# A change to a kernel

A Trainium2 kernel in raw Bass. Each change is traced through the code before it is run; then its result is given, and at the end why.

## The inputs

From the reference program:

~~~python
D_MODEL = 1024
BATCH = 1
SEQ = 512
DEPTH = 1
PLE_DIM = 256
NSA_HEADS = 8
NSA_KV_GROUPS = 2
NSA_REP = NSA_HEADS // NSA_KV_GROUPS
NSA_HEAD_DIM = 64
NSA_WIDTH = NSA_HEADS * NSA_HEAD_DIM
CMP_BLOCK = 32
CMP_STRIDE = 16
SEL_BLOCK = 64
N_SEL = 16
WINDOW = 512
SEL_Q_CHUNK = 16
MLA_HEADS = 8
Q_LORA = 256
KV_LORA = 128
QK_NOPE = 64
QK_ROPE = 32
V_DIM = 64
MLA_WIDTH = MLA_HEADS * V_DIM
ROPE_THETA = 10000.0
MAX_POS_OFFSET = 4096
D_FF = 2816
CONV_WIDTH = 3
Q_BLOCK = 128
EPS = 1e-6
NEG = -1e30
BIG = 1e9
IN_SIZES = (NSA_WIDTH, 6 * NSA_KV_GROUPS * NSA_HEAD_DIM, 3 * NSA_HEADS, Q_LORA, KV_LORA, QK_ROPE, 2 * D_MODEL)
N_IN = NSA_WIDTH + 6 * NSA_KV_GROUPS * NSA_HEAD_DIM + 3 * NSA_HEADS + Q_LORA + KV_LORA + QK_ROPE + 2 * D_MODEL
DEPTH_2 = 2
CHUNK = 64
N_A = DEPTH_2 // 2
N_B = DEPTH_2 - N_A
HGRN_EXPAND = 128
HGRN_HEADS = D_MODEL // 128
HGRN_FDIM = HGRN_HEADS * HGRN_EXPAND
HGRN_VDIM = D_MODEL // HGRN_HEADS
DIFF_HEADS = D_MODEL // 128
REL_BUCKETS = 32
def setup_inputs(seed=0):
    out = dict(first_inputs(seed))
    for name, value in second_inputs(seed + 1).items():
        if name != "x":
            out[name + "_2"] = value
    return out
def setup_inputs(seed=0):
    import zlib
    import numpy as np
    out = dict(_drawn_inputs(seed))
    spreads = {}
    factors = {'nsa_pos_k': 7.295,
     'nsa_ck_b1': 23.104,
     'nsa_cv_b1': 3.869,
     'mla_g_q': 3.298,
     'b_conv': 3.005,
     'b_norm_pre_2': 5.26,
     'b_norm_post_2': 2.934,
     'b_subln_2': 3.035}
    for name, (base, spread) in spreads.items():
        noise = np.random.default_rng([zlib.crc32(name.encode()), seed]).standard_normal(out[name].shape)
        drawn = base * np.exp(spread * noise) if base else spread * noise
        out[name] = jnp.asarray(drawn.astype(out[name].dtype))
    for name, factor in factors.items():
        out[name] = (out[name] * factor).astype(out[name].dtype)
    return out
~~~

## The kernel

This version passes the check below. Parts that the changes do not touch are left out, as marked.

~~~python
import math
from contextlib import ExitStack
import numpy as np
import concourse.bass as bass
from concourse import mybir
F32 = mybir.dt.float32
F32R = mybir.dt.float32r
I32 = mybir.dt.int32
U8 = mybir.dt.uint8
ALU = mybir.AluOpType
ACT = mybir.ActivationFunctionType
AX_X = mybir.AxisListType.X
P = 128
T, D = 512, 1024
TT = T // P
KD = D // P
# ... lines 17 to 20 left out
CMP_L, CMP_S = 32, 16
# ... lines 22 to 28 left out
NTOK = 3 * NH + QL + KVL + ROPE
O_MERGE = O_TOK + NTOK
FF = 2816
NFF = FF // P
# ... lines 33 to 36 left out
NFF2 = FF2 // P
LEVELS = (1, 2, 4, 8, 16, 32, 64)
HW2 = T // 2
BUCKETS, MAXDIST = 32, 128
LAM_INIT = 0.8 - 0.6 * math.exp(-0.3 * 1)
N_ROWS = 17
RAW, SLOT, HL = 2, 2048, 3
WHOLE = ("w_uq", "w_ukv")
BRANCHES = ("br_nsa", "br_mla")
# ... lines 46 to 51 stand in the diff
TRI = 1280
def rel_segments():
    half = BUCKETS // 2
    exact = half // 2
# ... lines 56 to 70 left out
def weight_slots(t):
    slots = []
    def add(name, i, *parts):
        slots.append((name, i, parts))
# ... lines 75 to 82 left out
    def blocks(name, w, b, i0=0):
# ... lines 84 to 142 left out
    for name in ("kq0",) + DENSE_KV:
# ... lines 144 to 146 left out
        else:
            for i in range(2):
                add(name, i, *[(lambda s, j=j: s.rearrange("p (k j c) -> p k j c", k=KD, j=2)[:, :, j, :],
                                w[:, (2 * p + i) * P:(2 * p + i + 1) * P].rearrange("(k p) c -> p k c", p=P))
                               for j, w in enumerate((t["w_kv_2"], t["b_w_q_2"][0]))])
    blocks4("d_out", t["b_w_out_2"][0])
    cols8("up1", t["mlp_w_up_2"][1], 0, FF2)
    rows2("down1", t["mlp_w_down_2"][1], NFF2)
    return slots
GROUPS = [("kv01", 2, "act"), ("q", 4, "act"), ("kv24", 2, "act"), ("kv35", 4, "vec"), ("tok", 4, "vec"),
# ... lines 157 to 164 stand in the diff
        out[name] = (at, reader, by[reader])
        at += n
        by[reader] += n
    return out
GT = group_table()
# ... lines 170 to 172 left out
NEXT = ("kv01", "up", "ple_gate", "qf0", "up0", "kq0", "up1")
# ... lines 174 to 185 left out
NORMS = ("mix", "ffn", "raw", "hgrn", "mlp0", "kvq", "mlp1")
ROWS = {"w_o": KD, "down": NFF, "ple_gate": KD, "h_out": KD, "down0": NFF2, "d_out": KD, "down1": NFF2}
BORDERS = {"w_o": "up", "down": "ple_gate", "h_out": "up0", "down0": "kq0", "d_out": "up1"}
EARLY = ("w_o", "down", "down0", "down1")
UNITS_NSA, UNITS_MLA, UNITS_DIFF = 2 * NH, MH, 2 * HH
TOKEN_MAJOR = ("kv35",)
TOKEN_BLOCKS = ("tok", "hi0", "hi1", "hg0", "hg1", "dv0", "dv1")
# ... lines 193 to 198 stand in the diff
    with ExitStack() as ctx:
        ctx.enter_context(nc.allow_non_contiguous_dma(reason="a few hundred biases and positions, once"))
        def sb(name, shape, dt=F32):
            return ctx.enter_context(nc.sbuf_tensor(name, shape, dt))
        def sem(name):
            return ctx.enter_context(nc.semaphore(name))
        bank = [ctx.enter_context(nc.psum_tensor(f"bank{i}", [P, 512], F32)) for i in range(8)]
        X_ = sb("X", [P, TT, D + 8])
        X = X_[:, :, 0:D]
        BIG = sb("BIG", [P, 8 * 2048 + 32])
        with ExitStack() as first:
            def sb1(name, shape):
                return first.enter_context(nc.sbuf_tensor(name, shape, F32))
            HT = sb1("HT", [P, KD, T])
            GM = sb1("GM", [P, 8192])
            PB = sb1("PB", [P, 5 * TRI])
            sb1("raw_below", [P, RAW * SLOT])
            turnbuf = sb1("turnbuf", [P, HL * 2 * D])
        HXh = sb("HXh", [P, KD, T], F32R)
        HX2h = sb("HX2h", [P, KD, T], F32R)
        HXl = sb("HXl", [P, KD, T], F32R)
        HX2l = sb("HX2l", [P, KD, T], F32R)
        PT = sb("pb_rest", [P, 5 * TRI - KD * T], F32R)
        raw = sb("raw", [P, RAW, SLOT])
        WHL = sb("WHL", [P, HL, 2, D], F32R)
        GB = sb("GB", [P, D])
# ... lines 225 to 256 left out
        uT = big(0, 8 * 2048).rearrange("p (f t) -> p f t", t=T)
# ... lines 258 to 294 left out
        def prob(p, x, qt):
# ... lines 296 to 299 left out
            at = 2 * ((p - 1 if 1 < p < P_MLA else p % P_MLA) % 3) + x
# ... lines 301 to 318 left out
        SC, TURN, OUT = (bank[5], bank[7]), bank[1], bank[3]
# ... lines 320 to 345 left out
        C_GQ, C_GKV, C_BCONV = 56, 58, 59
        NROW = 2 * FF // P
        C_CONV = C_BCONV + NROW
        CUT = 3 * NROW // 2
# ... lines 350 to 355 left out
        small_in, lam_in, mix_in, rows_in, pos_in, p_in, sub_in, head_gain_in = (sem(s) for s in (
            "small_in", "lam_in", "mix_in", "rows_in", "pos_in", "p_in", "sub_in", "head_gain_in"))
        ring_full = [sem(f"ring_full{i}") for i in range(RAW)]
        ring_used = sem("ring_used")
        consts = sem("consts")
        pool_chain, vec_chain, act_chain = sem("pool_chain"), sem("vec_chain"), sem("act_chain")
        cols_psum, cols_ready = sem("cols_psum"), sem("cols_ready")
        ss_ready, rstd_ready, xn_ready = sem("ss_ready"), sem("rstd_ready"), sem("xn_ready")
        tp_full, ht_act, ht_vec = sem("tp_full"), sem("ht_act"), sem("ht_vec")
        gates_late = sem("gates_late")
        y_full, y_half, yss_ready, yr_ready = sem("y_full"), sem("y_half"), sem("yss_ready"), sem("yr_ready")
        t_full, x_ready, gain_in = sem("t_full"), sem("x_ready"), sem("gain_in")
        ps_full = sem("ps_full")
        w_hi, w_lo, x_hi, x_lo = sem("w_hi"), sem("w_lo"), sem("x_hi"), sem("x_lo")
        kx_ready, w_scaled = sem("kx_ready"), sem("w_scaled")
        ps_free = {"act": sem("ps_free_act"), "vec": sem("ps_free_vec")}
        mss_ready, mr_ready, mtok_ready = sem("mss_ready"), sem("mr_ready"), sem("mtok_ready")
        mct_psum, mct_ready = sem("mct_psum"), sem("mct_ready")
        trig_arg, trig_ready, gates_ready = sem("trig_arg"), sem("trig_ready"), sem("gates_ready")
        hid_psum, hid_ready, kvc_psum, kvc_ready = (sem(s) for s in ("hid_psum", "hid_ready", "kvc_psum", "kvc_ready"))
        cs_psum, cs_shift, cs_exp, cs_prob, pc_psum, pc_ready = (sem(s) for s in (
            "cs_psum", "cs_shift", "cs_exp", "cs_prob", "pc_psum", "pc_ready"))
        s_full, p_biased, p_exp, p_scaled = (sem(s) for s in ("s_full", "p_biased", "p_exp", "p_scaled"))
        pt_psum, pt_act, pt_vec, pv_done, o_evac = (sem(s) for s in ("pt_psum", "pt_act", "pt_vec", "pv_done", "o_evac"))
        mq_psum, mq_copied, mk_copied, mtok_done = (sem(s) for s in ("mq_psum", "mq_copied", "mk_copied", "mtok_done"))
        mt_psum, mt_evac = sem("mt_psum"), sem("mt_evac")
        conv_act, conv_vec, gelu_ready, u_ready = (sem(s) for s in ("conv_act", "conv_vec", "gelu_ready", "u_ready"))
        ps_free["conv"] = conv_vec
# ... lines 384 to 389 stand in the diff
        kst_psum, kst_ready, kvs_psum, state_ready = (sem(s) for s in ("kst_psum", "kst_ready", "kvs_psum", "state_ready"))
        ho_psum, ho_ss, ho_r, on_ready, ot_psum, ot_evac = (sem(s) for s in (
            "ho_psum", "ho_ss", "ho_r", "on_ready", "ot_psum", "ot_evac"))
        rel_out, rel_in, hgz = sem("rel_out"), [sem(f"rel_in{h}") for h in range(HH)], sem("hgz")
        br_hi, br_lo = sem("br_hi"), sem("br_lo")
        vec_lam, act_lam, merged = sem("vec_lam"), sem("act_lam"), sem("merged")
        stored, first_in, cmp_in = sem("stored"), sem("first_in"), [sem(f"cmp_in{j}") for j in range(2)]
        table_in, last_half = sem("table_in"), sem("last_half")
        slots = weight_slots(t)
        slot_at = {(name, i): n for n, (name, i, _) in enumerate(slots)}
        def place(n):
            return n % RAW
        full_after, added = [], [0] * RAW
        for n, (_, _, parts) in enumerate(slots):
            added[place(n)] += 16 * (len(parts) - (n == 0))
# ... lines 405 to 411 stand in the diff
        class Chain:
            def __init__(self, eng, s):
                self.eng, self.s, self.n = eng, s, 0
# ... lines 415 to 417 left out
            def settle(self):
                self.eng.wait_ge(self.s, self.n)
# ... lines 420 to 427 left out
        HALF_FREE = {"h_out": 6, "d_out": 11}
        slot_free, unit_free, n_used = [], [], 0
        outs = {"w_o": (y_full, 4), "down": (y_full, 8), "ple_gate": (gate_psum, 4), "h_out": (y_full, 16),
# ... lines 431 to 437 stand in the diff
                    elif name in HALF_FREE and 2 * i + j == KD // 2 - 1:
                        unit_free.append((y_half, HALF_FREE[name]))
                    elif name in outs and 2 * i + j == ROWS[name] - 1:
                        unit_free.append(outs[name])
                    elif name in BRANCHES and j == 1:
                        unit_free.append((ps_full, GT["br"][0] + 8 * i + (8 if name == "br_mla" else 4)))
                    elif name in BRANCHES:
                        n_used += 1
                        unit_free.append((ring_used, n_used))
                    elif name in outs or name in TOKEN_MAJOR and j == 0 or name in TOKEN_BLOCKS and (i % 2, j) != (1, 1):
                        n_used += 1
                        unit_free.append((ring_used, n_used))
                    elif name in TOKEN_MAJOR:
# ... lines 451 to 456 stand in the diff
            else:
                slot_free.append((mq_psum, TT))
        last = len(slots)
# ... lines 460 to 479 stand in the diff
            return None if ring_before[w] is None else unit_free[ring_before[w]]
# ... lines 481 to 486 stand in the diff
            if slots[n][0] in ROWS or slots[n][0] in TOKEN_MAJOR + TOKEN_BLOCKS + BRANCHES + ("q", "ple"):
                return s[:, j * D:(j + 1) * D], lambda part: split_buf(w, part)
            return s.rearrange("p (k a c) -> p k a c", k=KD, a=2)[:, :, j, :], \
                lambda part: split_buf(w, part).rearrange("p (k c) -> p k c", k=KD)
        def ht0(n):
            return 8 * n + 8 * sum(1 for h in HALVES if h < n)
        def ybank(tt, h, r=0):
# ... lines 494 to 510 left out
        block = ctx.enter_context(nc.Block())
        @block.sync
        def _(sp):
            def row_tables():
# ... lines 515 to 521 left out
                for j in range(3):
                    for lo, hi in ((j * NROW, min((j + 1) * NROW, CUT)), (max(j * NROW, CUT), (j + 1) * NROW)):
                        if lo >= hi:
                            continue
                        part, r0 = (1, lo) if lo < CUT else (2, lo - CUT)
# ... lines 527 to 557 left out
        def _(pool):
# ... lines 559 to 579 left out
            def scaled(u):
                n, j = units[unit_at["kq0", 0] + u]
                pool.wait_ge(ring_full[place(n)], full_after[n])
# ... lines 583 to 596 left out
            def map_stats(h):
                i = HH + h
                o = orr[:, i % 2, :]
                pool.wait_ge(ho_ss, 4 * (i + 1))
                pool.wait_ge(on_ready, i - 1)
                chain(g.tensor_scalar(oss[:, i % 2, :], oss[:, i % 2, :], 1.0 / P, EPS, ALU.mult, ALU.add))
                chain.settle()
# ... lines 604 to 609 stand in the diff
                    if r:
                        pool.wait_ge(x_ready, 4 * r)
                    y0 = yss[:, 2 * tt:2 * tt + 1]
                    if r == 2:
                        chain(g.tensor_scalar(yms[:, tt:tt + 1], y0, EPS, None, ALU.add))
                    else:
                        chain(g.tensor_scalar(yms[:, tt:tt + 1], y0, yss[:, 2 * tt + 1:2 * tt + 2], EPS, ALU.add,
                                              ALU.add))
# ... lines 618 to 631 left out
                if r == 4:
                    pool.wait_ge(x_ready, 4 * r + 3)
                    scaled(2)
                    scaled(3)
                y_root(3)
                norm_tile(r + 1, 2)
                if halves:
# ... lines 639 to 645 stand in the diff
                    norm_tile(r + 1, TT - 1)
            def head_stats(i):
                pool.wait_ge(ho_ss, 4 * (i + 1))
                if i >= 2:
# ... lines 650 to 660 left out
            pool.dma_start(subg[:, :], t["b_subln_2"].to_broadcast([P, P])).then_inc(sub_in, 16)
            pool.dma_start(lamt[:, :, :], t["b_lambda_2"].to_broadcast([P, 4, DH])).then_inc(lam_in, 16)
# ... lines 663 to 668 left out
            chain(g.affine_select(out=rowok[:, 0:1], in_=rowok[:, 0:1], compare_op=ALU.is_ge, fill=0.0,
                                  base=-(CMP_L - 1), pattern=[[0, 1]], channel_multiplier=1))
# ... lines 671 to 779 left out
        def _(act):
# ... lines 781 to 783 left out
            def copy(dst, src, **k):
                return a.activation(dst, src, ACT.Copy, **k)
            done = [0]
            def split(w):
                while done[0] <= min(w, n_units - 1):
                    u = done[0]
                    if slots[units[u][0]][0][:2] in ("kq", "dv"):
# ... lines 791 to 796 stand in the diff
                    if free is not None:
                        act.wait_ge(*free)
                    src, dst = raw_unit(u)
                    copy(dst(0), src).then_inc(w_hi, 1)
                    done[0] += 1
            def rows_split(name, x, ready):
                nk, w = ROWS[name], unit_at[name, 0]
                def high(k):
                    act.wait_ge(*ready(k))
                    if k >= KD:
                        act.wait_ge(*unit_free[w + k - KD])
                    copy(row_x(name, k)[0], x[:, k, :]).then_inc(x_hi, 1)
                if name in EARLY:
                    split(w + 2)
                else:
                    for k in range(4):
                        high(k)
                        if k == 1:
                            split(w + 2)
                for k in range(nk):
                    if k + 4 < nk:
                        high(k + 4)
                    if k < nk - 3:
                        split(w + k + HL)
                if name in BORDERS:
                    split(unit_at[BORDERS[name], 0] + 1)
            def rows_begin(x, name, ready):
                for k in range(4):
                    act.wait_ge(*ready(k))
                    copy(row_x(name, k)[0], x[:, k, :]).then_inc(x_hi, 1)
            def wait_group(name, i):
                act.wait_ge(ps_full, GT[name][0] + i + 1)
# ... lines 829 to 840 left out
            def y_squares(r, tt, halves=range(2)):
# ... lines 842 to 846 left out
                for h in range(1) if r == 2 else halves:
# ... lines 848 to 851 left out
                    src, dst = (gate[:, tt, :], PB[:, 2048:3072]) if r == 2 else \
# ... lines 853 to 910 left out
            def evac(name, i, dst, func=ACT.Copy, **k):
                wait_group(name, i)
                return a.activation(dst, bank[(GT[name][0] + i) % 4][0:P, 0:dst.shape[-1]], func, **k)
# ... lines 914 to 1085 left out
            for i in range(3):
                act.wait_ge(mct_psum, i + 1)
                dst, c = ((cqT[:, 0, :], C_GQ), (cqT[:, 1, :], C_GQ + 1), (ckvT, C_GKV))[i]
# ... lines 1089 to 1103 left out
            for tt in range(TT):
                if tt + 1 < TT:
                    q_tokens(tt + 1)
                for i in range(4):
                    act.wait_ge(mt_psum, 4 * tt + i + 1)
                    dst = (mqT, mkT)[i % 2]
# ... lines 1110 to 1196 left out
            out_high(6)
            head_evac(b_)
            out_high(7)
            split(w + 7)
# ... lines 1201 to 1218 stand in the diff
                n = 4 * U_DIFF + 8 * h + (0, 2, 6)[i]
                for x in range(2):
                    for qt in PIECES[i]:
                        n += 1
# ... lines 1223 to 1226 left out
            def map_evac(h, i):
# ... lines 1228 to 1230 left out
                copy(map_turned(h)[:, 512 * i:512 * (i + 1)], TURN[:, :]).then_inc(pt_act, 1)
            def map_out_evac(h):
                act.wait_ge(ot_psum, HH + h + 1)
                copy(dQ[:, h, :], OUT[:, :]).then_inc(ot_evac, 1)
# ... lines 1235 to 1315 left out
        def _(vec):
# ... lines 1317 to 1329 left out
            def split(w):
                while done[0] <= min(w, n_units - 1):
                    u = done[0]
                    vec.wait_ge(w_hi, u + 1)
                    src, dst = raw_unit(u)
                    v.tensor_tensor(dst(1), src, dst(0).bitcast(F32), ALU.subtract).then_inc(w_lo, 1)
                    done[0] += 1
            def rows_split(name, x, begin=True):
                nk, w = ROWS[name], unit_at[name, 0]
                def low(k):
                    vec.wait_ge(x_hi, x0[name] + k + 1)
                    xh, xl = row_x(name, k)
                    v.tensor_tensor(xl, x[:, k, :], xh.bitcast(F32), ALU.subtract).then_inc(x_lo, 1)
                if begin:
                    for k in range(4):
                        low(k)
                        if k == 1 and name not in EARLY:
                            split(w + 2)
                    if name in EARLY:
                        return
                else:
                    split(w + 2)
                for k in range(nk):
                    if k + 4 < nk:
                        low(k + 4)
                    if k < nk - 3:
                        split(w + k + HL)
                if name in BORDERS:
                    split(unit_at[BORDERS[name], 0] + 1)
# ... lines 1359 to 1457 left out
            def wait_group(name, i):
                vec.wait_ge(ps_full, GT[name][0] + i + 1)
                return bank[(GT[name][0] + i) % 4]
# ... lines 1461 to 1523 left out
                v.tensor_copy(vsw[:, tt, :, :].rearrange("p j c -> p (j c)"), b[:, 0:256]).then_inc(ps_free["vec"], 1)
# ... lines 1525 to 1544 left out
                v.tensor_copy(tok[:, tt, :], b[:, 0:NTOK]).then_inc(ps_free["vec"], 1)
# ... lines 1546 to 1724 left out
                    v.tensor_tensor(mergedT[:, f, :], b[:, :], gm[:, f, :], ALU.mult).then_inc(ps_free["vec"], 1)
# ... lines 1726 to 1729 left out
                    v.tensor_tensor(tmp, b[:, :], gm[:, KD + f, :], ALU.mult).then_inc(ps_free["vec"], 1)
# ... lines 1731 to 1853 left out
            for p in range(HH // 2):
                a_, b_ = 2 * p - 2, 2 * p - 1
                for s in range(NL + 1):
# ... lines 1857 to 1871 left out
                    if s == 3 and p in (0, 2):
                        for tt in range(TT):
                            vec.wait_ge(ps_full, GT[f"hi{p // 2}"][0] + tt + 1)
# ... lines 1875 to 1889 left out
            out_low(6)
            out_low(7)
            split(w + 7)
# ... lines 1893 to 1907 stand in the diff
            w0 = unit_at["dv0", 0]
            def bias_ready(h):
                vec.wait_ge(rel_in[h], 32)
                for m in (2 * h, 2 * h + 1):
                    chain(v.memset(bias_master(m)[0:DH, T - DH:T], MASKED))
                chain.settle()
# ... lines 1914 to 1959 left out
                    v.tensor_copy(dV[:, tt, HALF * p:HALF * (p + 1)], DB[tt][:, :]).then_inc(ps_free["vec"], 1)
# ... lines 1961 to 2024 left out
        def _(pe):
# ... lines 2026 to 2030 left out
            def unit(name, i):
                w = unit_at[name, i]
                pe.wait_ge(w_lo, w + 1)
                return split_buf(w, 0), split_buf(w, 1)
# ... lines 2035 to 2048 left out
            def feature_product(b, w, x, k):
                m.matmul(b[:, :], w[0][:, k, :], x[0][:, k, :], start=(k == 0), stop=False)
                m.matmul(b[:, :], w[0][:, k, :], x[1][:, k, :], start=False, stop=False)
                return m.matmul(b[:, :], w[1][:, k, :], x[0][:, k, :], start=False, stop=(k == KD - 1))
# ... lines 2053 to 2069 left out
            def half_product(n, i, half):
                r, b = n - 1, bank[i]
                wh, wl = (y.rearrange("p (k c) -> p k c", k=KD) for y in unit(NEXT[n], i))
# ... lines 2073 to 2095 left out
            def split_features(name, n, norm=None, x=(HXh, HXl), i0=0):
                for i in range(i0, n):
                    w = [y.rearrange("p (k c) -> p k c", k=KD) for y in unit(name, i)]
                    begun = i == 0 and norm in (0, 1, 3, 4, 5, 6)
                    b = bank[GT[name][0] % 4] if begun else group(name, i)
                    for k in range(4 if begun else 0, KD):
                        if i == 0:
                            x_wait(norm, k)
                        ins = feature_product(b, w, x, k)
                    ins.then_inc(ps_full, 1)
            def split_tokens(name, n=D, x=(HXh, HXl), first_block=0):
                for s in range(first_block, -(-n // 256)):
                    c = min(256, n - 256 * s)
                    for half in range(2):
                        wh, wl = (w[:, 0:KD // 2 * c].rearrange("p (k c) -> p k c", c=c)
                                  for w in unit(name, 2 * s + half))
                        for tt in range(TT):
                            b = group(name, 4 * s + tt) if half == 0 else bank[(GT[name][0] + 4 * s + tt) % 4]
                            for k in range(KD // 2):
# ... lines 2115 to 2118 left out
                                ins = m.matmul(b[:, 0:c], xl, wh[:, k, :], start=False, stop=end)
                            if half == 1:
                                ins.then_inc(ps_full, 1)
                            elif tt == TT - 1:
                                ins.then_inc(ring_used, 1)
            def split_rows(name, s_last, norm=None, turn=None):
                nk = ROWS[name]
                def products(k, tt, wh, wl, halves=range(2)):
# ... lines 2127 to 2135 stand in the diff
                                           start=(k == 0 and i == 0), stop=(k == nk - 1 and i == 2))
                    return ins
                def x_ready_for(k):
                    if name == "ple_gate":
                        pe.wait_ge(ht_vec, ht0(2) + KD + k + 1)
                    else:
                        pe.wait_ge(x_lo, x0[name] + k + 1)
                if name == "ple_gate":
                    for half in range(2):
                        for k in range(3):
                            w = unit(name, k)
                            pe.wait_ge(ht_vec, ht0(2) + KD * half + k + 1)
                            for tt in (2 * half, 2 * half + 1):
                                if k == 0 and half == 0:
                                    pe.wait_ge(t_full, 8 + 2 * (tt + 3))
                                elif k == 0:
                                    pe.wait_ge(ht_vec, ht0(2) + KD + (6 if tt == 2 else 8))
# ... lines 2153 to 2215 left out
            def token_quarter(u):
                wh, wl = (w[:, 0:2 * NTOK].rearrange("p (k c) -> p k c", k=2) for w in unit("tok", u))
# ... lines 2218 to 2540 left out
            def level_product(p, s):
# ... lines 2542 to 2549 left out
                for x in range(2):
                    h = 2 * p + x
                    for c in range(TT):
                        cs_ = slice(c * P, (c + 1) * P)
                        if s:
                            at = x * HW2 + c * DH
# ... lines 2556 to 2565 left out
            def bank_wait(block, i):
# ... lines 2567 to 2570 left out
                _, reader, at = GT[DENSE[block - 1]]
                pe.wait_ge(ps_free[reader], at + i + 1)
            def dense(c, middle=None):
                block, u = divmod(c, 4)
# ... lines 2575 to 2582 left out
                wh, wl = (y.rearrange("p (k c) -> p k c", k=2) for y in unit(name, u))
# ... lines 2584 to 2597 left out
            def out_product(k, tts=range(TT), name="h_out", last=TT - 1):
                half, j, u = k // KD, k % 2, k // 2
                wh, wl = (y.rearrange("p (k c) -> p k c", k=2)[:, j, :] for y in unit(name, u))
# ... lines 2601 to 2603 left out
                for tt in tts:
                    if half == k == 0:
                        _, reader, at = GT["hg1" if name == "h_out" else "kq3"]
# ... lines 2607 to 2665 left out
            out_product(KD, (0, 2), last=2)
            out_product(KD + 1, (0, 2), last=2)
            for tt in range(TT):
                for k in range(KD + 2, 2 * KD):
# ... lines 2670 to 2678 stand in the diff
            def kv_dense(d, part=None):
                c, half = divmod(d, 2)
                block, u = divmod(c, 4)
                name = DENSE_KV[block]
                def bank_free(i):
                    if half or u and name[:2] == "dv":
                        return
                    if block:
                        _, reader, at = GT[DENSE_KV[block - 1]]
                        pe.wait_ge(ps_free[reader], at + i + 1)
                    elif i >= 2:
                        pe.wait_ge(ps_free["act"], GT["kq0"][2] + 2 * i - 3)
                if name[:2] == "kq":
# ... lines 2692 to 2696 left out
                    if half and part != 0:
                        ins.then_inc(ps_full, 1)
                    return
                wh, wl = (y.rearrange("p (k c) -> p k c", k=2) for y in unit(name, u))
                for tt in (2 * half, 2 * half + 1) if part is None else (2 * half + part,):
                    if u == 0:
                        if block:
                            _, reader, at = GT[DENSE_KV[block - 1]]
                            pe.wait_ge(ps_free[reader], at + tt + 1)
# ... lines 2706 to 2716 left out
            def map_scores(h, i):
# ... lines 2718 to 2722 left out
                for qt in PIECES[i]:
                    n = P * (qt + 1)
                    for x in range(2):
                        hs = slice(x * DH, (x + 1) * DH)
                        dst = SC[x][:, 384 if qt == 0 else 0:512 if qt == 0 else n]
# ... lines 2728 to 2834 left out
def kernel(**inputs):
# ... lines 2836 to 2839 left out
    for name in _INS:
        a = np.ascontiguousarray(inputs[name])
        arrays[f"in_{name}_dram"] = a
        args.append(nc.dram_tensor(f"in_{name}_dram", a.shape, mybir.dt.from_np(a.dtype), kind="ExternalInput").ap())
# ... lines 2844 to 2847 left out
~~~

## The check

Each version is built for the chip and then run in the instruction-level simulator with its race detector on. The run must end, and the outputs must be finite and agree with the reference within bounds. A version can fail by a data race, a semaphore race, a deadlock, NaN or inf, wrong values, a read of memory that it has not written, or a refusal by the build. The simulator fills memory that was never written with NaN and refuses most reads of bytes that still belong to an earlier tile.

## Change 1, to the kernel above

~~~diff
--- before.py
+++ after.py
@@ -46,6 +46,11 @@
 DENSE_KV = ("dv0", "kq1", "kq2", "dv1", "kq3")
 DENSE = ("hi0", "qf1", "hg0", "qf2", "hi1", "qf3", "hg1")
 HALF = D // 2
+UPS = ("up0", "up1")
+NCL, CL0 = 8, 6
+NPAIR = (NFF2 - NCL) // 2
+LHS = ("A11", "S2", "S1", "S3", "A12", "A22", "S4")
+NSUM = 7
 QOFF = {3: 0, 2: 512, 0: 896, 1: 1024}
 QORDER = (3, 2, 0, 1)
 PIECES = ((3,), (2, 0), (1,))
@@ -157,8 +162,8 @@
           ("merge", 16, "act"), ("br", 16, "vec"), ("up", 2 * NFF, "conv"),
           ("qf0", 4, "act"), ("hi0", 4, "vec"), ("qf1", 4, "act"), ("hg0", 4, "act"), ("qf2", 4, "act"),
           ("hi1", 4, "vec"), ("qf3", 4, "act"), ("hg1", 4, "act"),
-          ("up0", NFF2, "act"), ("kq0", 4, "act"), ("dv0", 4, "vec"), ("kq1", 4, "act"), ("kq2", 4, "act"),
-          ("dv1", 4, "vec"), ("kq3", 4, "act"), ("up1", NFF2, "act")]
+          ("up0", NCL, "act"), ("kq0", 4, "act"), ("dv0", 4, "vec"), ("kq1", 4, "act"), ("kq2", 4, "act"),
+          ("dv1", 4, "vec"), ("kq3", 4, "act"), ("up1", NCL, "act")]
 def group_table():
     at, by, out = 0, {"act": 0, "vec": 0, "conv": 0}, {}
     for name, n, reader in GROUPS:
@@ -193,6 +198,12 @@
 J_MLA, J_DIFF = UNITS_NSA, UNITS_NSA + UNITS_MLA
 P_MLA, P_ALL = UNITS_NSA // 2, (UNITS_NSA + UNITS_MLA) // 2
 U_DIFF = J_DIFF
+def strassen_slot(name, i):
+    return name in UPS and CL0 <= 2 * i < CL0 + 2 * NPAIR
+def tile_of(c):
+    return c if c < CL0 else c + 2 * NPAIR
+def up_done(l, c):
+    return NFF + NCL * l + c + 1
 def job_of(u):
     return u if u < U_DIFF else J_DIFF + (u - U_DIFF) // 2
 def program(nc, t, out):
@@ -384,6 +395,10 @@
         pt_in_psum, pt_hi, pt_lo, gate_psum, gate_ready, eg_ready = (sem(s) for s in (
             "pt_in_psum", "pt_hi", "pt_lo", "gate_psum", "gate_ready", "eg_ready"))
         relu_ready = sem("relu_ready")
+        lhs_sum, rhs_part, rhs_sum, rhs_hi, rhs_lo = (sem(s) for s in (
+            "lhs_sum", "rhs_part", "rhs_sum", "rhs_hi", "rhs_lo"))
+        st_full, st_keep, st_sum, sq_ready = (sem(s) for s in (
+            "st_full", "st_keep", "st_sum", "sq_ready"))
         lv_ready, lv_psum, lv_masked, hs_ready = (sem(s) for s in ("lv_ready", "lv_psum", "lv_masked", "hs_ready"))
         klv_ready, s_set, s_grown, ks_ready = (sem(s) for s in (
             "klv_ready", "s_set", "s_grown", "ks_ready"))
@@ -405,7 +420,11 @@
             full_after.append(added[place(n)])
         units, unit_at = [], {}
         for n, (name, i, _) in enumerate(slots):
-            if name not in WHOLE:
+            if strassen_slot(name, i):
+                for j, part in enumerate(LHS):
+                    unit_at[name, part, i - CL0 // 2] = len(units)
+                    units.append((n, j))
+            elif name not in WHOLE:
                 for j in range(2):
                     unit_at[name, 2 * i + j] = len(units)
                     units.append((n, j))
@@ -431,7 +450,11 @@
                 "down0": (y_full, 20), "d_out": (y_full, 24), "down1": (y_full, 28)}
         for n, (name, i, _) in enumerate(slots):
             g0 = GT[name][0] if name in GT else None
-            if name not in WHOLE:
+            if strassen_slot(name, i):
+                for j in range(len(LHS)):
+                    unit_free.append((st_full, len(LHS) * (NPAIR * int(name[2:]) + i - CL0 // 2) + j + 1))
+                slot_free.append((w_lo, len(unit_free)))
+            elif name not in WHOLE:
                 for j in range(2):
                     if name == "ple":
                         unit_free.append((y_full, 12))
@@ -451,6 +474,9 @@
                         unit_free.append((ps_full, g0 + 4 * (i + 1)))
                     elif name in TOKEN_BLOCKS:
                         unit_free.append((ps_full, g0 + 4 * (i // 2 + 1)))
+                    elif name in UPS:
+                        f = 2 * i + j
+                        unit_free.append((ps_full, g0 + (f if f < CL0 else f - 2 * NPAIR) + 1))
                     else:
                         unit_free.append((ps_full, g0 + 2 * i + j + 1))
                 slot_free.append((w_lo, len(unit_free)))
@@ -460,20 +486,49 @@
         n_units = sum(1 for n, _ in units if n < last)
         extra = {unit_at[NEXT[n], 0] + j: j for n in HALVES if n not in (0, 3) for j in range(2)}
         extra.update({unit_at["ple", 0]: 0, unit_at["ple", 1]: 1, unit_at["qf0", 3]: 0})
-        ring_place, ring_before, latest = {}, {}, {}
+        ring_place, ring_before, latest, half_place = {}, {}, {}, 0
         for w in range(n_units):
             if w not in extra:
-                ring_place[w] = len(ring_place) % HL
-                ring_before[w] = latest.get(ring_place[w])
-                latest[ring_place[w]] = w
+                n = 1 if strassen_slot(*slots[units[w][0]][:2]) else 2
+                ring_place[w] = half_place % (2 * HL)
+                ring_before[w] = latest.get(ring_place[w] + n - 1)
+                for h in range(n):
+                    latest[ring_place[w] + h] = w
+                half_place += n
+        def upto(w):
+            return max(u for u, b in ring_before.items() if b is not None and b <= w)
         extra_free = {"up": unit_free[unit_at["w_o", 3]], "ple_gate": unit_free[unit_at["down", 3]],
                       "ple": unit_free[unit_at["ple_gate", 1]], "qf0": (y_full, 12), "up0": (on_ready, HH),
                       "kq0": unit_free[unit_at["down0", 3]], "up1": (ot_psum, 2 * HH)}
+        def lhs(n, part):
+            if part in ("S1", "S2", "S4"):
+                x = {"S1": GB[:, 0:HALF], "S2": GB[:, HALF:D], "S4": PB[:, 5888:6400]}[part]
+                return x.rearrange("p (k c) -> p k c", k=KD // 2)
+            a, h = (1, 0) if part == "S3" else (int(part[1]) - 1, int(part[2]) - 1)
+            return raw[:, place(n), :].rearrange("p (h k a c) -> p h k a c", h=2, k=KD // 2, a=2)[:, h, :, a, :]
+        def rhs(part):
+            h, c = int(part[1]) - 1, int(part[2]) - 1
+            return tuple(x[:, h * KD // 2:(h + 1) * KD // 2, c * HW2:(c + 1) * HW2] for x in (HXh, HXl))
+        def rhs_sums(i):
+            x = (HX2l, HX2h)[i // 2][:, :, :].rearrange("p k t -> p (k t)")
+            return tuple(x[:, D * (2 * (i % 2) + part):D * (2 * (i % 2) + part + 1)]
+                         .rearrange("p (k c) -> p k c", k=KD // 2) for part in range(2))
+        def rhs_raw(i, part=1):
+            x = (PB[:, 0:4 * D], GM[:, 0:4 * D])[i // 2]
+            return x[:, D * (2 * (i % 2) + part):D * (2 * (i % 2) + part + 1)].rearrange("p (k c) -> p k c", k=KD // 2)
+        st_m1, st_u2, st_u4 = (PB[:, 5120 + HW2 * i:5120 + HW2 * (i + 1)] for i in range(3))
+        def st_bank(q, i):
+            return bank[4 * (1 - q % 2) + i // 2][:, HW2 * (i % 2):HW2 * (i % 2 + 1)]
+        def relu_buf(l, c):
+            n = (NCL * l + c) % 2
+            return PB[:, 4096 + 512 * n:4608 + 512 * n]
         def split_buf(w, part):
             if w in extra:
                 k = 4 * extra[w] + 2 * part
                 return HX2h[:, k:k + 2, :].rearrange("p k t -> p (k t)")
-            return WHL[:, ring_place[w], part, :]
+            at = HALF * (ring_place[w] % 2)
+            n = HALF if strassen_slot(*slots[units[w][0]][:2]) else D
+            return WHL[:, ring_place[w] // 2, part, at:at + n]
         def split_free(w):
             if w in extra:
                 return extra_free[slots[units[w][0]][0]]
@@ -481,6 +536,8 @@
         def raw_unit(w):
             n, j = units[w]
             s = raw[:, place(n), :]
+            if strassen_slot(*slots[n][:2]):
+                return lhs(n, LHS[j]), lambda part: split_buf(w, part).rearrange("p (k c) -> p k c", k=KD // 2)
             if slots[n][0] == "tok":
                 k = 2 * NTOK
                 return s[:, j * k:(j + 1) * k], lambda part: split_buf(w, part)[:, 0:k]
@@ -604,6 +661,50 @@
                 chain(g.tensor_tensor(o, oss[:, i % 2, :], negh[:, 0:1].to_broadcast([P, TT]), ALU.pow))
                 chain.settle()
                 g.tensor_tensor(o, o, arec[:, h % 3, 0, :], ALU.mult).then_inc(ho_r, 1)
+            def block_sums(l, gain):
+                n, name = 4 + 2 * l, UPS[l]
+                def lhs_sums(q, parts):
+                    i = slot_at[name, CL0 // 2 + q]
+                    at = 4 * (NPAIR * l + q)
+                    for part in parts:
+                        if part == "S1":
+                            pool.wait_ge(ring_full[place(i)], full_after[i])
+                            if q:
+                                pool.wait_ge(w_lo, unit_at[name, "S1", q - 1] + 1)
+                            g.tensor_tensor(lhs(i, "S1"), lhs(i, "A21"), lhs(i, "A22"), ALU.add).then_inc(lhs_sum, 1)
+                        elif part == "S2":
+                            pool.wait_ge(lhs_sum, at + 1)
+                            g.tensor_tensor(lhs(i, "S2"), lhs(i, "S1"), lhs(i, "A11"),
+                                            ALU.subtract).then_inc(lhs_sum, 1)
+                        elif part == "S3":
+                            g.tensor_tensor(lhs(i, "S3"), lhs(i, "A11"), lhs(i, "A21"),
+                                            ALU.subtract).then_inc(lhs_sum, 1)
+                        else:
+                            pool.wait_ge(lhs_sum, at + 2)
+                            if q:
+                                pool.wait_ge(w_lo, unit_at[name, "S4", q - 1] + 1)
+                            g.tensor_tensor(lhs(i, "S4"), lhs(i, "A12"), lhs(i, "S2"),
+                                            ALU.subtract).then_inc(lhs_sum, 1)
+                pool.wait_ge(x_ready, 4 * n)
+                pool.wait_ge(ht_vec, ht0(n) + 2 * KD)
+                g.tensor_tensor(rhs_raw(0, 0), rhs("B12")[1].bitcast(F32), rhs("B11")[1].bitcast(F32),
+                                ALU.subtract).then_inc(rhs_part, 1)
+                pool.wait_ge(rhs_sum, 2 * l + 2)
+                pool.wait_ge(ps_full, GT[name][0] + 2)
+                g.tensor_tensor(rhs_raw(2), rhs_raw(1), rhs("B11")[0].bitcast(F32), ALU.subtract).then_inc(rhs_part, 1)
+                g.tensor_tensor(rhs_raw(3), rhs("B21")[0].bitcast(F32), rhs_raw(1), ALU.subtract).then_inc(rhs_part, 1)
+                pool.wait_ge(t_full, 8 * n)
+                lhs_sums(0, ("S1", "S2", "S3"))
+                pool.wait_ge(rhs_part, 5 * l + 2)
+                g.tensor_tensor(rhs_raw(2), rhs_raw(2), rhs("B11")[1].bitcast(F32), ALU.subtract).then_inc(rhs_part, 1)
+                pool.wait_ge(rhs_part, 5 * l + 3)
+                g.tensor_tensor(rhs_raw(3), rhs_raw(3), rhs("B21")[1].bitcast(F32), ALU.add).then_inc(rhs_part, 1)
+                lhs_sums(0, ("S4",))
+                for q in range(1, NPAIR):
+                    lhs_sums(q, ("S1", "S2", "S3", "S4"))
+                pool.wait_ge(w_lo, unit_at[name, "S4", NPAIR - 1] + 1)
+                if gain is not None:
+                    pool.dma_start(GB[:, :], gain.to_broadcast([P, D])).then_inc(gain_in, 16)
             def resid(r):
                 def y_root(tt):
                     pool.wait_ge(yss_ready, ycount(r, tt) + (2 if r != 2 else 1))
@@ -639,7 +740,9 @@
                     norm_tile(r + 1, 3)
                 nxt = (None, t["g_post_ffn"], t["g_ple"], t["a_norm_post_2"], t["mlp_norm_post_2"][0:1],
                        t["b_norm_post_2"], t["mlp_norm_post_2"][1:2])
-                if r + 1 < 7:
+                if r in (3, 5):
+                    block_sums((r - 3) // 2, nxt[r + 1])
+                elif r + 1 < 7:
                     pool.wait_ge(t_full, 8 * (r + 1))
                     pool.dma_start(GB[:, :], nxt[r + 1].to_broadcast([P, D])).then_inc(gain_in, 16)
                 if not halves:
@@ -791,6 +894,10 @@
                         act.wait_ge(w_scaled, u - unit_at["kq0", 0] + 1)
                     elif u == 0:
                         act.wait_ge(first_in, 16)
+                    elif strassen_slot(*slots[units[u][0]][:2]) and LHS[units[u][1]][0] == "S":
+                        name, i = slots[units[u][0]][:2]
+                        q = NPAIR * int(name[2:]) + i - CL0 // 2
+                        act.wait_ge(lhs_sum, 4 * q + int(LHS[units[u][1]][1]))
                     else:
                         act.wait_ge(ring_full[place(units[u][0])], full_after[units[u][0]])
                     free = split_free(u)
@@ -1201,18 +1308,52 @@
             split(unit_at["up0", 0] + 1)
             border(3)
             def mlp(name, l):
-                base = NFF2 * l
-                for f in range(NFF2):
-                    n = base + f
-                    if n >= 2:
-                        act.wait_ge(u_ready, NFF + n - 1)
-                    evac(name, f, PB[:, 3072 + 512 * (n % 2):3584 + 512 * (n % 2)], ACT.Relu) \
+                def ready(k):
+                    if CL0 <= k < CL0 + 2 * NPAIR:
+                        q = (k - CL0) // 2
+                        return sq_ready, NPAIR * l + q + 1
+                    return u_ready, up_done(l, k if k < CL0 else k - 2 * NPAIR)
+                def plain(c):
+                    if l or c >= 2:
+                        act.wait_ge(u_ready, up_done(l, c - 2) if c >= 2 else up_done(0, NCL + c - 2))
+                    wait_group(name, c)
+                    a.activation(relu_buf(l, c), bank[c % 4 if c < CL0 else c][:, :], ACT.Relu) \
                         .then_inc(ps_free["act"], 1)
-                    if f < NFF2 - 1:
-                        split(unit_at[name, f] + HL)
-                    if f == NFF2 - 2:
-                        rows_begin(uT, f"down{l}", lambda k: (u_ready, NFF + NFF2 * l + k + 1))
-                rows_split(f"down{l}", uT, lambda k: (u_ready, NFF + NFF2 * l + k + 1))
+                def rhs_high(i):
+                    act.wait_ge(*((rhs_sum, 2 * l + i + 1) if i < 2 else (rhs_part, 5 * l + i + 2)))
+                    copy(rhs_sums(i)[0], rhs_raw(i)).then_inc(rhs_hi, 1)
+                for c in range(CL0):
+                    plain(c)
+                    if c < 2:
+                        rhs_high(c)
+                    split(upto(unit_at[name, c]) if c >= 2 else unit_at[name, 4])
+                    if c == 4:
+                        rhs_high(2)
+                        rhs_high(3)
+                def squares(q):
+                    n, f = NPAIR * l + q, CL0 + 2 * q
+                    x = uT[:, f:f + 2, :].rearrange("p f t -> p (f t)")
+                    act.wait_ge(st_sum, NSUM * (n + 1))
+                    chain(a.activation(x, x, ACT.Relu))
+                    chain.settle()
+                    a.activation(x, x, ACT.Square).then_inc(sq_ready, 1)
+                for q in range(NPAIR):
+                    n = NPAIR * l + q
+                    act.wait_ge(st_full, len(LHS) * n + 1)
+                    if n:
+                        act.wait_ge(st_sum, NSUM * (n - 1) + 5)
+                    copy(st_m1, st_bank(q, 0)).then_inc(st_keep, 1)
+                    for part in LHS:
+                        split(upto(unit_at[name, part, q]))
+                        if part == "S2" and q:
+                            squares(q - 1)
+                squares(NPAIR - 1)
+                plain(CL0)
+                split(unit_at[name, NFF2 - 2] + HL)
+                act.wait_ge(st_full, len(LHS) * NPAIR * (l + 1))
+                rows_begin(uT, f"down{l}", ready)
+                plain(CL0 + 1)
+                rows_split(f"down{l}", uT, ready)
             mlp("up0", 0)
             border(4)
             def map_exp(h, i):
@@ -1893,15 +2034,76 @@
             split(unit_at["up0", 0] + 1)
             border(3)
             def mlp(name, l):
-                for f in range(NFF2):
-                    n = NFF2 * l + f
-                    if f == NFF2 - 1:
-                        rows_split(f"down{l}", uT)
-                    vec.wait_ge(ps_free["act"], GT[name][2] + f + 1)
-                    r = PB[:, 3072 + 512 * (n % 2):3584 + 512 * (n % 2)]
-                    v.tensor_tensor(uT[:, f, :], r, r, ALU.mult).then_inc(u_ready, 1)
-                    if f < NFF2 - 1:
-                        split(unit_at[name, f] + HL)
+                nh = 4 + 2 * l
+                def squared(c):
+                    vec.wait_ge(ps_free["act"], GT[name][2] + c + 1)
+                    r = relu_buf(l, c)
+                    v.tensor_tensor(uT[:, tile_of(c), :], r, r, ALU.mult).then_inc(u_ready, 1)
+                def rhs_low(i):
+                    vec.wait_ge(rhs_hi, 4 * l + i + 1)
+                    if i == 1:
+                        vec.wait_ge(rhs_part, 5 * l + 3)
+                    v.tensor_tensor(rhs_sums(i)[1], rhs_raw(i), rhs_sums(i)[0].bitcast(F32),
+                                    ALU.subtract).then_inc(rhs_lo, 1)
+                vec.wait_ge(ht_vec, ht0(nh) + 2 * KD)
+                chain(v.tensor_tensor(rhs_raw(0), rhs("B12")[0].bitcast(F32), rhs("B11")[0].bitcast(F32),
+                                      ALU.subtract))
+                chain.settle()
+                vec.wait_ge(rhs_part, 5 * l + 1)
+                v.tensor_tensor(rhs_raw(0), rhs_raw(0), rhs_raw(0, 0), ALU.add).then_inc(rhs_sum, 1)
+                vec.wait_ge(rhs_sum, 2 * l + 1)
+                chain(v.tensor_tensor(rhs_raw(1), rhs("B22")[0].bitcast(F32), rhs_raw(0), ALU.subtract))
+                chain.settle()
+                v.tensor_tensor(rhs_raw(1), rhs_raw(1), rhs("B22")[1].bitcast(F32), ALU.add).then_inc(rhs_sum, 1)
+                squared(0)
+                rhs_low(0)
+                squared(1)
+                squared(2)
+                split(upto(unit_at[name, 2]))
+                squared(3)
+                rhs_low(1)
+                split(upto(unit_at[name, 3]))
+                squared(4)
+                split(upto(unit_at[name, 4]))
+                rhs_low(2)
+                squared(5)
+                for q in range(NPAIR):
+                    n, at = NPAIR * l + q, len(LHS) * (NPAIR * l + q)
+                    c11, c12 = (uT[:, CL0 + 2 * q, HW2 * i:HW2 * (i + 1)] for i in range(2))
+                    c21, c22 = (uT[:, CL0 + 2 * q + 1, HW2 * i:HW2 * (i + 1)] for i in range(2))
+                    def add(dst, x, j):
+                        v.tensor_tensor(dst, x, st_bank(q, j), ALU.add).then_inc(st_sum, 1)
+                    split(upto(unit_at[name, "S4", q - 1] if q else unit_at[name, CL0 - 1]))
+                    vec.wait_ge(st_full, at + 2)
+                    vec.wait_ge(st_keep, n + 1)
+                    add(st_u2, st_m1, 1)
+                    if q == 0:
+                        rhs_low(3)
+                    split(upto(unit_at[name, "A11", q]))
+                    vec.wait_ge(st_full, at + 3)
+                    vec.wait_ge(st_sum, NSUM * n + 1)
+                    add(st_u4, st_u2, 2)
+                    split(upto(unit_at[name, "S2", q]))
+                    vec.wait_ge(st_full, at + 4)
+                    vec.wait_ge(st_sum, NSUM * n + 2)
+                    add(c22, st_u4, 3)
+                    add(c21, st_u2, 3)
+                    split(upto(unit_at[name, "S1", q]))
+                    vec.wait_ge(st_full, at + 5)
+                    add(c11, st_m1, 4)
+                    split(upto(unit_at[name, "S3", q]))
+                    vec.wait_ge(st_full, at + 6)
+                    vec.wait_ge(st_sum, NSUM * n + 4)
+                    add(c21, c21, 5)
+                    split(upto(unit_at[name, "A12", q]))
+                    vec.wait_ge(st_full, at + 7)
+                    add(c12, st_u4, 6)
+                    split(upto(unit_at[name, "A22", q]))
+                split(upto(unit_at[name, "S4", NPAIR - 1]))
+                squared(CL0)
+                split(unit_at[name, NFF2 - 2] + HL)
+                rows_split(f"down{l}", uT)
+                squared(CL0 + 1)
                 rows_split(f"down{l}", uT, False)
             mlp("up0", 0)
             border(4)
@@ -2127,9 +2329,12 @@
                     xh, xl = (x[:, tt * P:(tt + 1) * P] for x in row_x(name, k))
                     if k == 0 and name == "w_o":
                         pe.wait_ge(ps_free["vec"], GT["br"][2] + (14, 16, 10, 12)[tt])
-                    elif k == 0 and tt == (0 if name == "down" else 2) and name in EARLY:
-                        up = {"down": "up", "down0": "up0", "down1": "up1"}[name]
-                        pe.wait_ge(ps_free[GT[up][1]], GT[up][2] + (2 * NFF if up == "up" else NFF2))
+                    elif k == 0 and tt == 0 and name == "down":
+                        pe.wait_ge(ps_free[GT["up"][1]], GT["up"][2] + 2 * NFF)
+                    elif k == 0 and tt == 1 and name in EARLY and name != "down":
+                        pe.wait_ge(ps_free["act"], GT[UPS[int(name[4:])]][2] + NCL)
+                    elif k == 0 and tt == 2 and name in EARLY and name != "down":
+                        pe.wait_ge(st_sum, NSUM * NPAIR * (int(name[4:]) + 1))
                     for i, (x, w) in enumerate(((xh, wh), (xh, wl), (xl, wh))):
                         for h in halves:
                             ins = m.matmul(ybank(tt, h, 1 if name == "down" else 0)[:, :], x, w[:, h * HALF:(h + 1) * HALF],
@@ -2670,9 +2875,46 @@
                     if tt == TT - 1 and k in (KD + 4, 2 * KD - 2):
                         turn_tile(4, int(k > KD + 4))
                     out_product(k, (tt,))
+            def block_pairs(l):
+                name = UPS[l]
+                def block(q, part, x, i):
+                    w = unit_at[name, part, q]
+                    pe.wait_ge(w_lo, w + 1)
+                    wh, wl = (split_buf(w, j).rearrange("p (k c) -> p k c", k=KD // 2) for j in range(2))
+                    dst = st_bank(q, i)
+                    for k in range(KD // 2):
+                        m.matmul(dst, wh[:, k, :], x[0][:, k, :], start=(k == 0), stop=False)
+                        m.matmul(dst, wh[:, k, :], x[1][:, k, :], start=False, stop=False)
+                        ins = m.matmul(dst, wl[:, k, :], x[0][:, k, :], start=False, stop=(k == KD // 2 - 1))
+                    ins.then_inc(st_full, 1)
+                for q in range(NPAIR):
+                    if q == 1:
+                        pe.wait_ge(ps_free["act"], GT[name][2] + CL0)
+                    elif q:
+                        pe.wait_ge(st_sum, NSUM * (NPAIR * l + q - 1))
+                    block(q, "A11", rhs("B11"), 0)
+                    if q == 0:
+                        pe.wait_ge(rhs_lo, 4 * l + 2)
+                    block(q, "S2", rhs_sums(1), 1)
+                    block(q, "S1", rhs_sums(0), 2)
+                    if q == 0:
+                        pe.wait_ge(rhs_lo, 4 * l + 3)
+                    block(q, "S3", rhs_sums(2), 3)
+                    block(q, "A12", rhs("B21"), 4)
+                    if q == 0:
+                        pe.wait_ge(rhs_lo, 4 * l + 4)
+                    block(q, "A22", rhs_sums(3), 5)
+                    block(q, "S4", rhs("B22"), 6)
+                pe.wait_ge(st_sum, NSUM * (NPAIR * (l + 1) - 1))
+                for c in range(CL0, NCL):
+                    w = [y.rearrange("p (k c) -> p k c", k=KD) for y in unit(name, tile_of(c))]
+                    for k in range(KD):
+                        ins = feature_product(bank[c], w, (HXh, HXl), k)
+                    ins.then_inc(ps_full, 1)
             def mlp(l):
                 norm_halves(4 + 2 * l)
-                split_features(f"up{l}", NFF2, None, i0=4)
+                split_features(f"up{l}", CL0, None, i0=4)
+                block_pairs(l)
                 split_rows(f"down{l}", y_full, None, 5 if l == 0 else None)
             mlp(0)
             norm_halves(5)
~~~

### Trace

1. Hunks in order.
- Constants: `NCL, CL0 = 8, 6`, `NPAIR`, `LHS` (7 parts), `NSUM = 7`.
- `GROUPS`: `up0`, `up1` shrink to 8 groups.
- Helpers `strassen_slot`, `tile_of`, `up_done`; nine new semaphores.
- `units`, `unit_free`: 7 units per paired slot, freed by `st_full`.
- `WHL` ring in six half places; `upto`; views `lhs` (`GB`, `PB`, `raw`), `rhs` (`HXh`, `HXl`), `rhs_sums` (`HX2l`, `HX2h`), `rhs_raw` (`PB`, `GM`), `st_m1/u2/u4`, `st_bank`, `relu_buf`.
- Pool `block_sums`, called for r = 3, 5; gain DMA moved.
- ACT `split` and `mlp`; DVE `mlp`; PE `products` waits, `block_pairs`.

2. Counts. `ROWS["down0"] = NFF2` and `uT` is 16384/512 = 32 tiles, so NFF2 = 32, NPAIR = 12, paired slots i = 3..14, tiles 6..29; `tile_of(6) = 30`.

3. Addresses, bytes per partition from the base B after `BIG`. First layout: HT 0..16384, GM ..49152, PB ..74752, raw_below ..91136, turnbuf ..115712. Second: HXh 0..16384, HX2h ..32768, HXl ..49152, HX2l ..65536, PT ..74752, raw, WHL. The totals match. So `GM[:,0:4096]` is HX2h and `PB[:,0:4096]` is HX2l; `relu_buf` (4096..5120), `st_*` (5120..5888) and S4 (5888..6400) sit in PT, disjoint. No new allocation.

4. Aliases of the sums. `rhs_raw(i)` (part 1) lies on `rhs_sums(i)[1]`, and `rhs_raw(0,0)` on `rhs_sums(0)[0]`. `rhs_low` is in place under two names. `rhs_high(0)` overwrites `rhs_raw(0,0)` after `rhs_sum >= 1`, the completion of its only reader. `rhs_low(1)` overwrites `rhs_raw(1)`, read by Pool's parts 2 and 3; `vec.wait_ge(rhs_part, 5*l+3)` covers them. Each PE read under the HX2 name follows a write under that name by `rhs_high` or `rhs_low`.

5. Can the `extra` units of `up0` (HX2h k 0..7, whose bytes include those of `rhs_raw(2)`, `rhs_raw(3)`) still be in use? Pool writes only after `pool.wait_ge(ps_full, GT[name][0] + 2)`, both features done. Closed.

6. Algebra. T1 = B12−B11, T2 = B22−T1, raw2 = T2−B11 = B22−B12, raw3 = B21−T2. With S1 = A21+A22, S2 = S1−A11, S3 = A11−A21, S4 = A12−S2: P1 = A11B11, u2 = P1+S2T2, u4 = u2+S1T1, c11 = P1+A12B21, c12 = u4+S4B22, c22 = u4+S3·raw2, c21 = u2+S3·raw2+A22(B21−T2). This is the Winograd form. But `lhs` names `a = part[1]` the output tile and `h = part[2]` the K half, `rhs` names K half then token half, matching C = A·B. S3 is written over A21's place (a=1, h=0), after S1 has read it: `pool.wait_ge(lhs_sum, at+1)` precedes. Values agree.

7. Ring. Let full units before occupy pairs of places. Twelve pairs add 84 half places, a multiple of 6, so unit 30 starts on an even place. For half units `ring_before[w]` is w−6, except the first six: A11, S2 follow unit 3 or its ring predecessor, and so on. With units 2..5 in the ring: A11_0, S2_0 wait unit 3; S1_0, S3_0 unit 4; A12_0, A22_0 unit 5; S4_0 waits A11_0. Unit 30 takes places of the 6th and 5th last (S2_11, S1_11) and waits on S1_11, `st_full` in matmul order, which the Trainium skill's TensorE page states completes in program order.

8. Deadlock in the lead-in? ACT c=3 splits A11_0, S2_0; S2 needs `lhs_sum >= 2`. Pool needs `rhs_sum >= 2` (DVE's opening), `ps_full >= g0+2`, and `ring_full` of slot 3, freed by `w_lo` of unit 3. DVE issues `split(upto(unit 2))` after `squared(2)`; ACT splits to unit 4 at c=0. Feature 2 on PE needs `w_lo` of unit 2. The passing code's `split_features(..., i0=4)` shows features 0..3 belong to `norm_halves`; unit 2 has its low half from where? DVE before `border(3)` ran `split(unit_at["up0", 0] + 1)`, units 0 and 1 only. In `mlp` DVE runs `squared(0)`, `rhs_low(0)`, `squared(1)`, `squared(2)` with no `split` between them.

9. Following that. `squared(2)` waits `ps_free["act"] >= GT[2]+3`, from `plain(2)`, which waits `ps_full >= g0+3`, feature 2, which waits `w_lo >= unit 2 + 1` in `unit()`. The old loop split to unit 3 right after `squared(0)`, so it does not show that `border(3)` splits further. The ACT line `split(... unit_at[name, 4])` at c<2 presumes unit 4's predecessor is free early: `extra` removes units 0 and 1 from the ring only when 4 is in `HALVES`, and features 2, 3 run inside `norm_halves`. `border` on DVE and `half_product` are left out; `half_product(n, i, half)` uses `bank[i]` and `unit(NEXT[n], i)`. Since step 5's extras exist so that more units are resident for half products, `border` must split them for its own tiles to turn; the deciding lines are not printed, so no finding rests here. Unit 4's low half: DVE `split(upto(unit 2))` reaches unit 5, before feature 4. Fine.

10. Banks. q=0 uses banks 4..7, q=1 banks 0..3; two products share a bank. `add(st_u2, st_m1, 1)` reads bank 4 columns 256..512 after `st_full >= 2`, when PE is on bank 5. But of this pair's products ACT's `copy(st_m1, st_bank(q, 0))` waits only for the first, `st_full >= 7n+1`: it reads bank 4 columns 0..256 while PE runs `block(q, "S2", ..., 1)` into bank 4 columns 256..512. Does anything hold S2 behind `st_keep`? PE waits `rhs_lo >= 2` and `w_lo` of S2. For q=0, ACT splits S2_0 at c=3, before the copy. For q≥1, S2_q is split at `upto(S1_{q-1})`, also before the copy. Nothing orders them. The Trainium skill's PSUM page states that a TensorE write and another engine's read of one bank and quadrant collide even on disjoint columns, with wrong reads.

11. Same pattern on DVE: `add(st_u4, st_u2, 2)` after `st_full >= at+3` reads bank 5's first half while block 3 writes its second; `add(c11, st_m1, 4)` against block 5 likewise. Block 3's waits (`rhs_lo`, `w_lo` of S3) come from DVE instructions issued before that add. Unordered on all 24 pairs.

12. Written-bits: `start=(k==0)` for the second half clears bits after the first group has finished accumulating; data stays. Harmless.

13. Semaphores. `w_lo` comes from DVE only, `lhs_sum` from Pool in order S1, S2, S3, S4 = 1..4, matching `int(part[1])`. `sq_ready`, `u_ready` counts (`NFF + 8l + c + 1`) agree. `c12`, `c11` are read by `squares` after `st_sum >= 7(n+1)`. `GB` reuse follows `t_full >= 8n`, and the gain DMA follows `w_lo` of S4_11.

14. Weighing. The algebra, ring and counts close; the lead-in of step 9 rests on unprinted lines. The printed fault is the shared bank: ACT's copy of `st_bank(0, 0)` unordered against PE's S2 product in bank 4, met at the first pair of layer 0. The forecast is a bank conflict reported as a data race.

Verdict before the run: it fails with a data race (chance of passing: 42 in 100).

### Result

The version failed with a data race.

~~~text
PsumBankConflict: PSUM bank conflict (core 0): Activation READ(bank4) and the earlier PE WRITE(bank4) both use PSUM bank 4, partitions 0-31, and nothing orders them: the earlier instruction is PE instruction #6300 and engine Activation is only synchronized with PE instructions through #6288.
Prior Instruction I-15947 :  PE Matmult out=[dt.float32@bank4_set+256:[[512, 128], [1, 256]]] in=[dt.float32r@HX2l_set+2816:[[4096, 128], [1, 256]], dt.float32r@WHL_set+1920:[[6144, 128], [1, 128]]] start_tensor_calc=False stop_tensor_calc=True tile_size=(128, 128) tile_position=(0, 0)  update:S[st_full]++1
Current Instruction I-3248 : ACT Activation wait:S[st_full]>=1 out=[dt.float32@PB_set+5120:[[6400, 128], [1, 256]]] in=[dt.float32@bank4_set:[[512, 128], [1, 256]], 0, 1, 0] func=ActivationFunctionType.Copy  update:S[st_keep]++1
~~~

## Trying a fix

Steps 10 and 11 found it. PE #6300 ends S2's twelve matmuls into `bank4_set+256`; Activation's `st_full>=1` covers A11 through #6288. A repair must hold each first-half reader until its bank's second product completes: `act` copy, `st_u4` add and `c11` add.

~~~diff
--- before.py
+++ after.py
@@ -1340,5 +1340,5 @@
                 for q in range(NPAIR):
                     n = NPAIR * l + q
-                    act.wait_ge(st_full, len(LHS) * n + 1)
+                    act.wait_ge(st_full, len(LHS) * n + 2)
                     if n:
                         act.wait_ge(st_sum, NSUM * (n - 1) + 5)
@@ -2081,5 +2081,5 @@
                         rhs_low(3)
                     split(upto(unit_at[name, "A11", q]))
-                    vec.wait_ge(st_full, at + 3)
+                    vec.wait_ge(st_full, at + 4)
                     vec.wait_ge(st_sum, NSUM * n + 1)
                     add(st_u4, st_u2, 2)
@@ -2090,5 +2090,5 @@
                     add(c21, st_u2, 3)
                     split(upto(unit_at[name, "S1", q]))
-                    vec.wait_ge(st_full, at + 5)
+                    vec.wait_ge(st_full, at + 6)
                     add(c11, st_m1, 4)
                     split(upto(unit_at[name, "S3", q]))
~~~

Each reader now follows both products of its bank; PE returns to that bank after `st_sum` for the whole pair. The longer waits should not deadlock: S2, S3 and A22 are split before them, and `rhs_low(2)` and `rhs_low(3)` precede the DVE waits that need them. What remains is a later fault that the first pair hid, perhaps in the reuse of PB or in waits on lines left out. Chance of passing: 77 in 100.

The patched version passed the check.

The pass confirms that the conflict is gone; the patched version was not run on a chip. The three waits cure the fault and keep all seven block products. They give up the overlap of ACT's copy with S2, of the `st_u4` add with S3 and of the `c11` add with A22. No run tested a hunk alone, so the two DVE waits are not proven needed by a run. The "must" in the try was too strict: `block_pairs` could instead wait on `st_keep` before S2 and on `st_sum` before S3 and A22, so that each product follows the read of its bank's first half. No run tried that.

## Why change 1 failed

The deciding rule is on the Trainium skill's PSUM page: a TensorE write and another engine's access to one bank and quadrant may not overlap, even on disjoint columns. On a chip that overlap is reported as status 1004, and the colliding read mostly gets wrong data. Before the change each `up0` or `up1` feature had a whole bank, and its reader's wait on `ps_full` covered the bank's last product.

The trace in hindsight. The forecast was right. Step 10 decided it. Step 11's DVE fault follows by the same rule; no run reports it, and the patched version removes it together with the first.

Steps 8 and 9 rested on left-out lines (`border`, `half_product`); the failing run reached the first pair and the patched version keeps that lead-in and passes, so no deadlock lies there. Steps 5 and 7 assumed 4 is in `HALVES`, which is not printed. Step 2 inferred NFF2 = 32 from the size of `uT`. The pass in the simulator supports the algebra of step 6.

To carry over. When a change packs two matmul outputs into one PSUM bank, check that every ACT or DVE access to that bank is ordered, before or after, against every PE write to the same bank and 32-partition quadrant, whatever the columns. A wait that covers only the access's own columns is not enough unless PE's later writes to that bank and quadrant are held until the access is done.
